# A change to a kernel

A Trainium2 kernel in raw Bass. Each change is traced through the code before it is run; then its result is given, and at the end why.

## The inputs

From the reference program:

~~~python
D_MODEL = 1024
BATCH = 1
SEQ = 256
DEPTH = 2
N_A_LAYERS = DEPTH // 2
N_B_LAYERS = DEPTH - N_A_LAYERS
SSM_EXPAND = 2
D_INNER = SSM_EXPAND * D_MODEL
SSM_HEAD_DIM = 64
SSM_HEADS = D_INNER // SSM_HEAD_DIM
SSM_GROUPS = 4
SSM_STATE = 128
CONV_WIDTH = 4
CHUNK = 256
CONV_DIM = D_INNER + 2 * SSM_GROUPS * SSM_STATE
SSM_IN_DIM = D_INNER + CONV_DIM + SSM_HEADS
MLA_HEADS = 16
QK_NOPE = 64
QK_ROPE = 32
V_HEAD = 64
Q_LORA = 384
KV_LORA = 256
ROPE_BASE = 10000.0
Q_BLOCK = 128
MLA_IN_DIM = Q_LORA + MLA_HEADS * V_HEAD
EPS = 1e-6
MIX_WIDTH = D_MODEL
ATT_WIDTH = MIX_WIDTH // 2
FOURIER_WIDTH = MIX_WIDTH - ATT_WIDTH
N_HEADS = 8
HEAD_DIM = ATT_WIDTH // (2 * N_HEADS)
V_HEAD_DIM = 2 * HEAD_DIM
N_FGROUPS = 4
FGROUP_DIM = FOURIER_WIDTH // N_FGROUPS
IN_COLS = 3 * ATT_WIDTH + FOURIER_WIDTH
D_FF = ((8 * D_MODEL + 3 * 256 - 1) // (3 * 256)) * 256
LN_EPS = 1e-5
SUBLN_EPS = 1e-5
ALPHA = (2.0 * DEPTH) ** 0.25
BETA = (8.0 * DEPTH) ** -0.25
LAMBDA_STD = 0.1
def setup_inputs(seed=0):
    out = dict(first_inputs(seed))
    for name, value in second_inputs(seed + 1).items():
        if name != "x":
            out[name + "_2"] = value
    return out
def setup_inputs(seed=0):
    import zlib
    import numpy as np
    out = dict(_drawn_inputs(seed))
    spreads = {}
    factors = {'g_pre': 4.7,
     'ssm_conv_b': 4.995,
     'ssm_g_out': 7.182,
     'kv_g_in': 8.0,
     'kv_g_latent': 8.0,
     'mla_g_q': 8.0,
     'g_final': 5.251,
     'ln_in_g_2': 5.166,
     'ln_in_b_2': 3.84,
     'lam_params_2': 2.725,
     'subln_g_2': 40.258,
     'b_f_2': 35.855,
     'ln1_g_2': 3.946,
     'ln1_b_2': 3.719,
     'ln2_g_2': 3.865,
     'ln2_b_2': 10.217}
    for name, (base, spread) in spreads.items():
        noise = np.random.default_rng([zlib.crc32(name.encode()), seed]).standard_normal(out[name].shape)
        drawn = base * np.exp(spread * noise) if base else spread * noise
        out[name] = __import__('jax').numpy.asarray(drawn.astype(out[name].dtype))
    for name, factor in factors.items():
        out[name] = (out[name] * factor).astype(out[name].dtype)
    return out
~~~

## The kernel

This version passes the check below. Parts that the changes do not touch are left out, as marked.

~~~python
import math
from contextlib import ExitStack
import numpy as np
import concourse.bass as bass
from concourse import mybir
F32 = mybir.dt.float32
F32R = mybir.dt.float32r
I32 = mybir.dt.int32
ACT = mybir.ActivationFunctionType
ALU = mybir.AluOpType
AX = mybir.AxisListType.X
P = 128
S = 256
T = S // P
# ... lines 15 to 17 left out
D_INNER, SSM_HEADS, SSM_GROUPS, SSM_STATE, SSM_HD = 2048, 32, 4, 128, 64
CONV_DIM, CONV_W = D_INNER + 2 * SSM_GROUPS * SSM_STATE, 4
HPG = SSM_HEADS // SSM_GROUPS
GW = D_INNER // SSM_GROUPS
# ... lines 22 to 34 left out
UW = 2048
RAW, SPL = 3, 4
# ... lines 37 to 50 left out
def unit_plan():
    plan = [("bc", i) for i in range(4)] + [("xs", i) for i in range(8)]
# ... lines 53 to 65 left out
    return plan
Z_SPLITS = {3: 2, 6: 3, 9: 4, 13: 5}
Z_LOWS = {4: 2, 8: 3, 11: 4, 15: 5}
# ... lines 69 to 85 stand in the diff
    GAINED["cq", _i] = ("g_pre1", 4 * _i, 4, Q_LORA)
for _i in range(4):
    GAINED["gate", _i] = ("g_pre1", 4 * (_i % 2), 4, 512)
UNITS = unit_plan()
NU = len(UNITS)
UNIT = {name: n for n, name in enumerate(UNITS)}
# ... lines 92 to 98 left out
def fourier_count(kind, g):
    return F_ORDER.index((kind, g)) + 1
def copied_count(g):
    return sum(1 for k_, _ in F_ORDER[:fourier_count("pq", g)] if k_ == "pq")
def fill_plan():
    plan = [(("x", j), "v") for j in range(4)]
    plan += [(("xs", i), "a") for i in range(8)]
    plan += [(("y", g, j), "v") for g in range(SSM_GROUPS) for j in range(2)]
# ... lines 107 to 126 left out
FILL = {name: n for n, (name, _) in enumerate(FILLS)}
# ... lines 128 to 146 left out
def build(nc, x, wstream, tables, vecs, rows, pos, wsmall, wf, params, out):
    with ExitStack() as ctx:
        def sb(name, shape, dt=F32):
            return ctx.enter_context(nc.sbuf_tensor(name, shape, dt))
        def sem(name):
            return ctx.enter_context(nc.semaphore(name))
        raw = sb("raw", [P, RAW, UW])
        whi = sb("whi", [P, SPL, UW], F32R)
        wlo = sb("wlo", [P, SPL, UW], F32R)
# ... lines 156 to 172 left out
        arena = sb("arena", [P, 13312])
        ps = ctx.enter_context(nc.psum_tensor("ps", [P, 8, 512], F32))
        G = [ps[:, i, :] for i in range(4)]
        X = [ps[:, 4 + i, :] for i in range(2)]
        TP = [ps[:, 6 + i, :] for i in range(2)]
        def bank_of(f):
            return (TP + X)[f] if f < 4 else TP[f % 2]
# ... lines 180 to 202 left out
        ncl, ex, earg = sp[2], sp[3], sp[4][:, 0:32]
# ... lines 204 to 215 left out
        zb = arena[:, 0:4096].rearrange("p (t c) -> p t c", t=T)
        xsb = arena[:, 4096:8192].rearrange("p (t c) -> p t c", t=T)
        cbm = arena[:, 8192:9728].rearrange("p (g c) -> p g c", g=SSM_GROUPS)
# ... lines 219 to 225 stand in the diff
        idr = sb("idr", [P, 32], F32R)
        idf = sb("idf", [P, P], F32R)
        later = sb("later", [P, S], F32R)
        wsm = arena[:, 4096:4608].rearrange("p (k c) -> p k c", k=KT)
        xn = arena[:, 0:2048].rearrange("p (t c) -> p t c", t=T)
        junk = arena[:, 8192:10240].rearrange("p (t c) -> p t c", t=T)
        xsf = arena[:, 1024:2048].rearrange("p (r k c) -> p r k c", r=2, k=2)
        conv = arena[:, 3072:4096].rearrange("p (r c) -> p r c", r=4)
        qb = arena[:, 0:3072].rearrange("p (t c) -> p t c", t=T)
        kb = arena[:, 3072:6144].rearrange("p (t c) -> p t c", t=T)
        vb = arena[:, 6144:8192].rearrange("p (t c) -> p t c", t=T)
        gb = arena[:, 8192:10240].rearrange("p (t c) -> p t c", t=T)
        xn1 = arena[:, 6144:8192].rearrange("p (t c) -> p t c", t=T)
        cn = arena[:, 10240:10752].rearrange("p (t c) -> p t c", t=T)
        qn = arena[:, 10752:11520].rearrange("p (t c) -> p t c", t=T)
        qkr = arena[:, 10240:11264].rearrange("p (r c) -> p r c", r=2)
        smr = arena[:, 11264:12032].rearrange("p (r c) -> p r c", r=2)
        ptr = arena[:, 12032:12800].rearrange("p (r c) -> p r c", r=2)
        rtmp = arena[:, 12800:13312]
        qkt = arena[:, 0:2048].rearrange("p (k c) -> p k c", k=8)
        v2 = arena[:, 2048:3072].rearrange("p (t c) -> p t c", t=T)
        u2 = arena[:, 3072:4096].rearrange("p (t c) -> p t c", t=T)
        cw = arena[:, 4096:5120].rearrange("p (q k) -> p q k", q=2)
        pqr = arena[:, 11776:12800].rearrange("p (r q k) -> p r q k", r=2, q=2)
        dpr = arena[:, 5120:7168].rearrange("p (r c t k) -> p r c t k", r=2, c=2, t=T)
        dar = arena[:, 7168:8192].rearrange("p (r t k) -> p r t k", r=2, t=T)
        dpt = arena[:, 8192:9216].rearrange("p (r k) -> p r k", r=2)
        dsr = arena[:, 9216:10240].rearrange("p (r t k) -> p r t k", r=2, t=T)
        od = arena[:, 10240:11264].rearrange("p (t c) -> p t c", t=T)
        osq = arena[:, 11264:11776]
        wfs = arena[:, 12800:13312]
        sgr = arena[:, 0:1024].rearrange("p (r t c) -> p r t c", r=2, t=T)
        hfr = arena[:, 1024:2048].rearrange("p (r t c) -> p r t c", r=2, t=T)
        xsum = arena[:, 2048:4096].rearrange("p (t c) -> p t c", t=T)
        ws_done, dt_t, narrow_out, krope_psum = (
            sem("ws_done"), sem("dt_t"), sem("narrow_out"), sem("krope_psum"))
        x_in = [sem(f"x_in{t}") for t in range(T)]
# ... lines 263 to 269 stand in the diff
        tp_v, tp_a = sem("tp_v"), sem("tp_a")
        dve_step, act_step, pool_step = sem("dve_step"), sem("act_step"), sem("pool_step")
        const_set = sem("const_set")
# ... lines 273 to 281 left out
        cb_psum, cb_done = sem("cb_psum"), sem("cb_done")
        clh_hi, clh_done, ex_done, bc_psum, e_done, m_done = (
            sem("clh_hi"), sem("clh_done"), sem("ex_done"), sem("bc_psum"), sem("e_done"), sem("m_done"))
        xdt_done, xe_done, int_psum, int_read = (
            sem("xdt_done"), sem("xe_done"), sem("int_psum"), sem("int_read"))
        y_head, dx_done, y_raw, z_copied, z_silu = (
            sem("y_head"), sem("dx_done"), sem("y_raw"), sem("z_copied"), sem("z_silu"))
# ... lines 289 to 315 left out
            def until(self, name, ahead=AHEAD):
                while self.n < min(UNIT[name] + 1 + ahead, NU):
                    self.one(self.n)
                    self.n += 1
        def made(eng, name):
            eng.wait_ge(w_used, UNIT[name] + 1)
# ... lines 322 to 325 left out
        def _(sp):
            def load(u, slot):
                sp.dma_start(raw[:, slot, :], wstream[bass.ds(u, 1)].rearrange("a p n -> p (a n)")
                             ).then_inc(w_loaded[slot], 16)
            for t in range(T):
                sp.dma_start(res[:, t, :], x[t * P:(t + 1) * P, :]).then_inc(x_in[t], 16)
            for u in range(RAW):
                load(u, u)
            rounds = (NU - RAW) // RAW
            with sp.Fori(0, rounds, 1) as i:
                for j in range(RAW):
                    sp.wait_ge(w_lo_v, i * RAW + (j + 1))
                    sp.wait_ge(w_lo_p, i * RAW + (j + 1))
                    load(i * RAW + (RAW + j), j)
            whole = RAW + rounds * RAW
            for u in range(whole, NU):
                sp.wait_ge(w_lo_v, u + 1 - RAW)
                sp.wait_ge(w_lo_p, u + 1 - RAW)
                load(u, u % RAW)
            last = 2 * DEPTH
            for t in range(T):
                for b in range(2):
                    sp.wait_ge(ln_done, 2 * T * last + 2 * t + b + 1)
                    c = slice(b * 512, (b + 1) * 512)
# ... lines 350 to 352 left out
        def _(pe):
            def unit_ready(name):
                u = UNIT[name]
                pe.wait_ge(w_lo_v, u + 1)
                pe.wait_ge(w_lo_p, u + 1)
                return u % SPL
            def first_half_ready(name):
                u = UNIT[name]
                pe.wait_ge(w_lo_v, u + 1)
                return u % SPL
            def rest_ready(name, end):
                if end > UW // 2:
                    pe.wait_ge(w_lo_p, UNIT[name] + 1)
            def tile_products(name, t, ah, al, kts, nks, width, banks, first, last):
                s = first_half_ready(name)
                wh = whi[:, s, 0:nks * width].rearrange("p (k c) -> p k c", k=nks)
# ... lines 369 to 371 left out
                for i, k in enumerate(kts):
# ... lines 373 to 377 left out
                    for b in range(nb):
                        c = slice(b * cw, (b + 1) * cw)
# ... lines 380 to 383 left out
                    for b in range(nb):
                        c = slice(b * cw, (b + 1) * cw)
# ... lines 386 to 388 left out
            def streamed(name, ah, al, kts, nks, width, banks, first, last):
                for t in range(T):
                    mm = tile_products(name, t, ah, al, kts, nks, width, banks[t], first, last)
                mm.then_inc(w_used, 1)
            def turned(name, ah, al, bank, when=None):
                s = first_half_ready(name)
                wh = whi[:, s, :].rearrange("p (k c) -> p k c", k=KT)
                wl = wlo[:, s, :].rearrange("p (k c) -> p k c", k=KT)
                for c in range(2):
                    o = bank[:, c * S:(c + 1) * S]
                    cc = slice(c * P, (c + 1) * P)
# ... lines 400 to 410 left out
                mm.then_inc(w_used, 1)
# ... lines 412 to 430 left out
            def keep_busy(bank, n):
                for _ in range(n):
                    pe.matmul(bank, ones[:, :], ones[:, :].unsqueeze(1).to_broadcast([P, 4, P]),
                              start=True, stop=True)
            def narrow_turn(bank, c0):
                for t in range(T):
                    tr = pe.matmul(bank[:, c0 + t * 32:c0 + (t + 1) * 32], cumt[:, t * P:(t + 1) * P],
# ... lines 438 to 444 stand in the diff
                for j in range(4):
                    bank = bank_of(FILL["x", j])
                    for k in range(2):
# ... lines 448 to 451 left out
            keep_busy(G[3], 3)
# ... lines 453 to 460 left out
            def group_products(g):
                if g < 2:
                    pe.wait_ge((cum_done, clh_done)[g], 1)
                else:
                    pe.wait_ge(cb_done, g - 1)
# ... lines 466 to 472 left out
            for i in range(12):
                if i >= 4:
                    pe.wait_ge(conv_done, 2 * (i - 3))
                name = ("bc", i) if i < 4 else ("xs", i - 4)
# ... lines 477 to 505 left out
            def z_piece(q, k):
                c, i, t = q // 4, q // 2 % 2, q % 2
                if k == 0 and i == 0:
                    if c == 0:
                        pe.wait_ge(conv_done, 2 * (9 + t))
                    elif c < 3:
                        pe.wait_ge(z_copied, T * (c - 1) + t + 1)
                    else:
                        pe.wait_ge(y_raw, T * 2 + t + 1)
                bank = G[t] if c < 3 else G[2 + t]
                s = unit_ready(("z", 2 * c + i))
                wh = whi[:, s, :].rearrange("p (k c) -> p k c", k=4)
                wl = wlo[:, s, :].rearrange("p (k c) -> p k c", k=4)
                h_ = ahi[:, 4 * i + k, t * P:(t + 1) * P]
                l_ = alo[:, 4 * i + k, t * P:(t + 1) * P]
                pe.matmul(bank, h_, wh[:, k, :], start=(i == 0 and k == 0), stop=False,
                          skip_group_check=True)
                pe.matmul(bank, h_, wl[:, k, :], start=False, stop=False, skip_group_check=True)
                mm = pe.matmul(bank, l_, wh[:, k, :], start=False, stop=(i == 1 and k == 3),
                               skip_group_check=True)
                if t == 1 and k == 3:
                    mm.then_inc(w_used, 1)
# ... lines 528 to 546 stand in the diff
                          start=True, stop=False, skip_group_check=True)
                for j in range(2):
                    mm = pe.matmul(bank[:, j * S:(j + 1) * S],
# ... lines 550 to 567 stand in the diff
                m = mring[:, h % MR, :]
                o = slice(h % HPG * SSM_HD, (h % HPG + 1) * SSM_HD)
                xc = slice(h * SSM_HD, (h + 1) * SSM_HD)
                b0, b1 = YB[g % 2]
# ... lines 572 to 575 left out
            def y_turn(g):
                pe.wait_ge(y_raw, T * SSM_GROUPS)
# ... lines 578 to 589 left out
            for p in range(PAIRS):
                if p % 4 == INTER_AT:
                    inter(p // 4)
                if p + 2 < PAIRS:
# ... lines 594 to 603 left out
            pe.wait_ge(m_done, PAIRS)
            pe.wait_ge(int_read, SSM_GROUPS)
            y_turn(1)
            def half_products(name, t, b, ah, al, kts, bank, first, last):
                s_ = first_half_ready(name)
                c = slice(b * 512, (b + 1) * 512)
                for i, k in enumerate(kts):
                    rest_ready(name, (i + 1) * D)
                    wh = whi[:, s_, i * D:(i + 1) * D][:, c]
# ... lines 613 to 620 left out
            def acc_tail(stage, names, n0, ah_of, between):
# ... lines 622 to 624 left out
                for t, b, n in order:
# ... lines 626 to 632 left out
                    if t == 1 and b == 1:
                        mm.then_inc(w_used, 1)
                    elif n == last:
                        mm.then_inc(acc_psum, 1)
            def acc_units(stage, names, ah_of, first_wait, skew, between):
# ... lines 638 to 640 left out
                for n, (name, kts, ready) in enumerate(names[:whole]):
# ... lines 642 to 661 left out
            def banks_free():
                pe.wait_ge(y_raw, T * SSM_GROUPS)
# ... lines 664 to 679 left out
            for t in range(T):
# ... lines 681 to 686 left out
                else:
                    mm.then_inc(w_used, 1)
            narrow(X[0][0:64, 0:S], ahi, alo, 64).then_inc(ckv_psum, 1)
            cq_tile(0, 1).then_inc(w_used, 1)
            pe.wait_ge(narrow_out, 2)
            narrow_turn(X[1], 0).then_inc(krope_psum, 1)
            cq_tile(1, 1).then_inc(w_used, 1)
# ... lines 694 to 707 left out
            def part(n):
# ... lines 709 to 749 left out
                if last:
                    mm.then_inc(w_used, 1)
# ... lines 752 to 805 left out
            def o_half(q, t, b):
# ... lines 807 to 813 left out
                if (t, b) == (1, 1):
                    mm.then_inc(w_used, 1)
# ... lines 816 to 854 left out
            def lead_units(names, fills, banks, acc):
                for t in range(T):
                    pe.wait_ge(acc_read, 4 * acc + 2 * (t + 1))
                    for i, name in enumerate(names):
# ... lines 859 to 864 left out
                        if t == T - 1:
                            mm.then_inc(w_used, 1)
            for l in range(DEPTH):
# ... lines 868 to 878 left out
                v_products(0, 1).then_inc(w_used, 1)
                v_products(1, 0).then_inc(lead_t0, 1)
                v_products(1, 1).then_inc(w_used, 1)
                turned(("qk", l, 0), ahi, alo, G[0])
                turned(("qk", l, 2), ahi, alo, G[1])
                def side_piece(n):
# ... lines 885 to 908 left out
                    if done:
                        mm.then_inc(w_used, 1)
# ... lines 911 to 972 left out
                for h in range(NH + 1):
# ... lines 974 to 979 left out
                    for kind, g in fourier_steps(h):
                        fourier(kind, g)
# ... lines 982 to 987 left out
                def w_o_half(i, t, b):
# ... lines 989 to 991 left out
                    if (t, b) == (1, 1):
                        mm.then_inc(w_used, 1)
                for kind, g in fourier_steps(NH + 1):
                    fourier(kind, g)
                w_o_half(2, 0, 0)
                for kind, g in fourier_steps(NH + 2):
                    fourier(kind, g)
# ... lines 999 to 1049 left out
        def _(act):
            step = [0]
            def link(ins):
                step[0] += 1
                ins.then_inc(act_step, 1)
                act.wait_ge(act_step, step[0])
            def split_one(u):
                act.wait_ge(w_loaded[u % RAW], 16 * (u // RAW + 1))
                if u >= SPL:
                    act.wait_ge(w_used, u - SPL + 1)
                if UNITS[u] in GAINED:
                    gain, g0, n, w = GAINED[UNITS[u]]
                    for k in range(n):
                        c = slice(k * w, (k + 1) * w)
                        ins = act.activation(whi[:, u % SPL, c], raw[:, u % RAW, c], ACT.Identity,
# ... lines 1065 to 1071 stand in the diff
                n = r.stop - r.start
                if k == 2:
                    act.wait_ge(r_final, T)
# ... lines 1075 to 1094 left out
            def halves_hi(name, dst, k0, gain=None, n=2, also=None):
# ... lines 1096 to 1098 left out
                if gain is None:
                    ins = act.copy(dst[:, k0:k0 + n, :], bank[:, 0:n * S].rearrange("p (k c) -> p k c", k=n))
# ... lines 1101 to 1106 left out
            def tile_hi(name, t):
                for b in range(2):
                    f = FILL[(*name, t, b)]
                    act.wait_ge(tp_full, f + 1)
                    act.copy(ahi[:, 4 * b:4 * b + 4, t * P:(t + 1) * P],
                             TP[f % 2].rearrange("p (k c) -> p k c", k=4)).then_inc(tp_hi, 1)
# ... lines 1113 to 1115 left out
            split.until(("bc", 0), 0)
# ... lines 1117 to 1120 left out
            def dt_row_out():
                act.wait_ge(dt_t, 1)
                act.copy(cumt[:, :], X[0][0:64, 0:S]).then_inc(narrow_out, 1)
# ... lines 1124 to 1134 left out
            def last_taps(i):
                made(act, ("bc", i) if i < 4 else ("xs", i - 4))
# ... lines 1137 to 1153 left out
            def xs_out(i):
                f = FILL["xs", i]
                act.wait_ge(tp_full, f + 1)
                act.copy(xsb[:, :, i * S:(i + 1) * S], TP[f % 2].rearrange("p (t c) -> p t c", t=T)
                         ).then_inc(tp_a, 1)
            for i in range(12):
                split.until(("bc", i) if i < 4 else ("xs", i - 4))
# ... lines 1161 to 1167 left out
                if i == CUM_AT + 1:
                    act.wait_ge(cumt_psum, 1)
                    act.copy(clh[0:64, :], X[1][0:64, 0:S]).then_inc(clh_hi, 1)
# ... lines 1171 to 1178 left out
            def z_copy(c):
                made(act, ("z", 2 * c + 1))
                for t in range(T):
# ... lines 1182 to 1188 stand in the diff
                        e_ = bank[:, j * S + t * P:j * S + (t + 1) * P]
                        ins = act.activation(e_, e_, ACT.Exp, bias=ncl[:, t * 32 + h:t * 32 + h + 1])
                ins.then_inc(e_done, 1)
            act.wait_ge(cb_psum, SSM_GROUPS)
            act.activation(ex[:, 0:32], earg, ACT.Exp)
            act.activation(ex[:, 32:64], clx[:, 1, 0, :], ACT.Exp).then_inc(ex_done, 1)
# ... lines 1195 to 1200 left out
            for p in range(2, PAIRS):
# ... lines 1202 to 1239 left out
            act.wait_ge(y_raw, T * SSM_GROUPS)
# ... lines 1241 to 1252 left out
            act.copy(cumt[:, :], X[0][0:64, 0:S]).then_inc(narrow_out, 1)
# ... lines 1254 to 1264 left out
            def kv_out(hg, t, bank):
# ... lines 1266 to 1268 left out
                act.copy(kd[:, :, 0:NOPE], src[:, :, 0:NOPE])
                act.copy(vd, src[:, :, NOPE:NOPE + VH]).then_inc(kv_read, 1)
# ... lines 1271 to 1275 left out
            def uq_out(c, t, bank):
                act.copy(qb[:, t, c * 512:(c + 1) * 512], bank).then_inc(uq_read, 1)
# ... lines 1278 to 1286 left out
            def mla_qk(h):
# ... lines 1288 to 1291 left out
                act.copy(qkr[0:QKD, h % 2, :], TP[f % 2][0:QKD, :]).then_inc(tp_a, 1)
# ... lines 1293 to 1343 left out
            for l in range(DEPTH):
# ... lines 1345 to 1350 left out
                for q in range(2):
                    act.wait_ge(f_fold, 2 * l + q + 1)
                    act.copy(cw[:, q, :], X[q]).then_inc(cw_done, 1)
# ... lines 1354 to 1383 left out
                def fourier_out(kind, g):
                    act.wait_ge(f_full, 2 * NG * l + fourier_count(kind, g))
# ... lines 1386 to 1393 left out
                def diff_pt_out(h):
# ... lines 1395 to 1398 left out
                    act.copy(dpt[:, h % 2, :], TP[f % 2]).then_inc(tp_a, 1)
                probs(0)
                probs(1)
                for h in range(NH + 1):
# ... lines 1403 to 1416 left out
                    if h == 5:
                        made(act, ("vu", l, 3))
                        for t in range(T):
                            act.copy(u2[:, t, :], G[t]).then_inc(u_done, 1)
                    if h in D_SPLITS:
                        split.until((D_SPLITS[h][0], l, D_SPLITS[h][1]))
                for h in (NH + 1, NH + 2):
                    for kind, g in fourier_steps(h):
                        fourier_out(kind, g)
# ... lines 1426 to 1452 left out
        def _(dve):
            step = [0]
            def link(ins):
                step[0] += 1
                ins.then_inc(dve_step, 1)
                dve.wait_ge(dve_step, step[0])
            def split_one(u):
                dve.wait_ge(w_hi, u + 1)
                if UNITS[u] in GAINED:
                    gain, g0, n, w = GAINED[UNITS[u]]
                    for k in range(n):
                        c = slice(k * w, (k + 1) * w)
                        ins = dve.scalar_tensor_tensor(wlo[:, u % SPL, c], raw[:, u % RAW, c],
                                                       vcol(gain, g0 + k), whi[:, u % SPL, c].bitcast(F32),
                                                       ALU.mult, ALU.subtract)
                        if k * w < UW // 2 <= (k + 1) * w:
                            ins.then_inc(w_lo_v, 1)
                    ins.then_inc(w_lo_p, 1)
                    return
                c = slice(0, UW // 2)
                dve.tensor_tensor(wlo[:, u % SPL, c], raw[:, u % RAW, c],
                                  whi[:, u % SPL, c].bitcast(F32), ALU.subtract).then_inc(w_lo_v, 1)
                if u >= UNIT[WHOLE_FROM]:
                    if u == UNIT[WHOLE_FROM]:
                        dve.wait_ge(w_lo_p, u)
                    c = slice(UW // 2, UW)
                    dve.tensor_tensor(wlo[:, u % SPL, c], raw[:, u % RAW, c],
                                      whi[:, u % SPL, c].bitcast(F32), ALU.subtract).then_inc(w_lo_p, 1)
# ... lines 1481 to 1498 left out
                    dve.wait_ge(rs_done, T * n + t + 1)
                    dve.tensor_scalar(dst(t), src(t), rstd[:, 2 * n + t:2 * n + t + 1], None,
                                      ALU.mult).then_inc(xn_done, 1)
# ... lines 1502 to 1507 stand in the diff
                halves_lo(("x", j), ahi, alo, 2 * j, ("g_pre0", 2 * j))
            def trig_first():
                dve.wait_ge(pos_in, 16)
# ... lines 1511 to 1517 left out
                link(dve.tensor_scalar(turns, ang, 1.0 / (2 * math.pi), magic, ALU.mult, ALU.add))
# ... lines 1519 to 1522 left out
                link(dve.scalar_tensor_tensor(red, turns, -c1, ang, ALU.mult, ALU.add))
                link(dve.scalar_tensor_tensor(red, turns, -c2, red, ALU.mult, ALU.add))
                link(dve.scalar_tensor_tensor(red, turns, -c3, red, ALU.mult, ALU.add))
                dve.tensor_scalar(red, red, math.pi, -math.pi, ALU.min, ALU.max).then_inc(trig_pre, 1)
            def lam_first():
                lp = rowv("lam").rearrange("p (l f k) -> p l f k", l=DEPTH, f=4)
                for l in range(DEPTH):
                    for c in range(2):
                        link(dve.tensor_tensor(osq[:, 0:HD], lp[:, l, 2 * c, :], lp[:, l, 2 * c + 1, :],
                                               ALU.mult))
                        link(dve.tensor_reduce(lamv[:, 2 * l + c:2 * l + c + 1], osq[:, 0:HD], AX, ALU.add))
                dve.tensor_copy(lamv[:, 12:13], lamv[:, 0:1]).then_inc(lam_pre, 1)
            def trig_second():
                dve.wait_ge(trig_sin, 1)
                link(dve.tensor_tensor(trig[:, 4, :, :], trig[:, 3, :, :], trig[:, 3, :, :], ALU.mult))
                dve.tensor_scalar(trig[:, 4, :, :], trig[:, 4, :, :], -2.0, 1.0, ALU.mult, ALU.add
                                  ).then_inc(trig_done, 1)
                dve.wait_ge(lam_exp, 1)
                for l in range(DEPTH):
                    link(dve.tensor_scalar(lamv[:, 8 + l:9 + l], lamv[:, 5 + 2 * l:6 + 2 * l],
                                           lamv[:, 4 + 2 * l:5 + 2 * l], -lambda_init(l),
                                           ALU.subtract, ALU.add))
                    dve.tensor_scalar(vcol("subln", 2 * l, 2), vcol("subln", 2 * l, 2), 1.0 - lambda_init(l),
                                      None, ALU.mult)
            def dt_first():
                dve.wait_ge(row_in, 16)
                dve.wait_ge(dt_psum, 1)
                for t in range(T):
                    ins = dve.tensor_tensor(sp[2][:, t * 32:(t + 1) * 32], X[1][:, t * 32:(t + 1) * 32],
                                            rowv("dt_bias"), ALU.add)
# ... lines 1553 to 1556 left out
            def dt_ratio():
                dve.wait_ge(dt_exp, 1)
                link(dve.tensor_scalar(s1, e, 2.0, None, ALU.add))
# ... lines 1560 to 1563 left out
            def dt_series():
                for k in (15, 13, 11, 9):
                    link(dve.scalar_tensor_tensor(ac, ac, 1.0 / k, s2, ALU.add, ALU.mult))
            def dt_second():
                for k in (7, 5, 3):
                    link(dve.scalar_tensor_tensor(ac, ac, 1.0 / k, s2, ALU.add, ALU.mult))
                link(dve.scalar_tensor_tensor(ac, ac, 1.0, s1, ALU.add, ALU.mult))
                link(dve.scalar_tensor_tensor(dt, ac, 2.0, dt, ALU.mult, ALU.add))
# ... lines 1572 to 1577 left out
            def convolve(i):
                dve.wait_ge(tap_done, 2 * i + 2)
                for k in (2, 1, 0):
                    for n in (2 * i, 2 * i + 1):
# ... lines 1582 to 1586 left out
                        dve.scalar_tensor_tensor(acc, src, vcol("conv_w", CONV_W * ct + k), acc,
                                                 ALU.mult, ALU.add
                                                 ).then_inc(conv_step if k else conv_done, 1)
            def decay_inputs():
# ... lines 1591 to 1601 left out
                dve.tensor_copy(clh[64:P, :], ident[64:P, 0:1].to_broadcast([64, S]))
# ... lines 1603 to 1607 left out
            def group_masks(g):
                dve.wait_ge(cb_psum, g + 1)
                dve.tensor_tensor(cbm[:, g, :], X[g % 2][:, 0:384], const("mask3"), ALU.mult
                                  ).then_inc(cb_done, 1)
            for i in range(12):
                split.until(("bc", i) if i < 4 else ("xs", i - 4))
# ... lines 1614 to 1624 left out
                if i == CUM_AT + 1:
                    decay_lows()
                if i in (CB_AT, CB_AT + 1):
# ... lines 1628 to 1634 stand in the diff
                    dve.wait_ge(y_head, 2 * p + 2 - MR)
                r = 2 * p % MR
                m = mring[:, r:r + 2, :].rearrange("p j (t c) -> p j t c", t=T)
# ... lines 1638 to 1657 stand in the diff
            mixw(0)
            mixw(1)
            split.until(("z", 1))
            for p in range(PAIRS):
                if p >= 2:
                    mixw(p)
                if p % 4 == INTER_AT + 1:
# ... lines 1665 to 1669 left out
            y_out(SSM_GROUPS - 1)
            def gate_y(g):
                c = slice(g * GW, (g + 1) * GW)
                for t in range(T):
                    dve.wait_ge(z_silu, T * g + t + 1)
                    dve.wait_ge(y_raw, T * g + t + 1)
                    dve.tensor_tensor(zb[:, t, c], zb[:, t, c], xsb[:, t, c], ALU.mult
                                      ).then_inc(y_gated, 1)
            def norm_y(g):
                c = slice(g * GW, (g + 1) * GW)
# ... lines 1680 to 1707 left out
            def add_half(n, t, b, name, scale, dst):
# ... lines 1709 to 1712 left out
                c = slice(b * 512, (b + 1) * 512)
                dve.scalar_tensor_tensor(dst[:, t, c], res[:, t, c], scale, acc_bank(n, t, b), ALU.mult, ALU.add
                                         ).then_inc(acc_read, 1)
            def tile_lo(name, t):
                for b in range(2):
                    f = FILL[(*name, t, b)]
                    dve.wait_ge(tp_hi, HI_COUNT[f])
                    a = (slice(None), slice(4 * b, 4 * b + 4), slice(t * P, (t + 1) * P))
                    dve.tensor_tensor(alo[a], TP[f % 2].rearrange("p (k c) -> p k c", k=4),
# ... lines 1722 to 1739 left out
            for t in range(T):
                kc = slice(t * ROPE, (t + 1) * ROPE)
# ... lines 1742 to 1774 left out
            for t in range(T):
                kd = kb[:, t, :].rearrange("p (h w) -> p h w", w=QKD)
                kr = krope[:, t * ROPE:(t + 1) * ROPE].rearrange("p (h w) -> p h w", h=1)
                dve.tensor_copy(kd[:, :, NOPE:QKD], kr.to_broadcast([P, MH, ROPE])).then_inc(k_rope, 1)
# ... lines 1779 to 1802 left out
            def mla_pt_out(h):
# ... lines 1804 to 1807 left out
                dve.tensor_copy(ptr[:, h % 2, :], TP[f % 2][:, 0:384]).then_inc(tp_v, 1)
# ... lines 1809 to 1813 left out
            def gate_second(t):
                dve.wait_ge(gate_tanh, t + 1)
                c = gb[:, t, 512:1024]
                dve.scalar_tensor_tensor(c, c, 1.0, G[2 + t], ALU.add, ALU.mult).then_inc(gate_done, 1)
# ... lines 1818 to 1872 left out
            def stretch(n, t):
                dve.wait_ge(ln_rs, T * n + t + 1)
                for b in range(2):
                    c = slice(b * 512, (b + 1) * 512)
                    dve.scalar_tensor_tensor(res[:, t, c], xsum[:, t, c], rstd[:, 30 + t:31 + t],
                                             par[:, (n + 1) % 2, 1, c], ALU.mult, ALU.add).then_inc(ln_done, 1)
# ... lines 1879 to 1913 left out
            for l in range(DEPTH):
# ... lines 1915 to 1953 left out
                for h in range(NH + 1):
                    if h + 1 < NH:
                        scores_max(2 * h + 2)
                    for kind, g in fourier_steps(h):
                        if kind == "fy":
# ... lines 1959 to 1967 left out
                for t in range(T):
                    dve.wait_ge(do_psum, NH * (l + 1))
                    o_ = od[:, t, :].rearrange("p (h w) -> p h w", w=VD)
                    link(dve.tensor_tensor(
                        o_, G[2 + t].rearrange("p (h w) -> p h w", w=VD),
                        drc.rearrange("p (h c t) -> p h c t", c=2, t=T)[:, :, 0, t].unsqueeze(2).to_broadcast([P, NH, VD]), ALU.mult))
                    link(dve.tensor_tensor(osq, od[:, t, :], od[:, t, :], ALU.mult))
                    dve.tensor_reduce(oss[:, NH * t:NH * t + NH], osq.rearrange("p (h w) -> p h w", w=VD),
                                      AX, ALU.add).then_inc(do_ss, 1)
                for t in range(T):
                    o_ = od[:, t, :].rearrange("p (h w) -> p h w", w=VD)
                    dve.wait_ge(do_rs, T * l + t + 1)
                    dve.tensor_tensor(
                        o_, o_, ors[:, NH * t:NH * t + NH].unsqueeze(2).to_broadcast([P, NH, VD]),
# ... lines 1982 to 2044 left out
        def _(pool):
            step = [0]
            def link(ins):
                step[0] += 1
                ins.then_inc(pool_step, 1)
                pool.wait_ge(pool_step, step[0])
# ... lines 2051 to 2056 stand in the diff
                                   whi[:, u % SPL, c].bitcast(F32), ALU.subtract).then_inc(w_lo_p, 1)
            split = Splitter(pool, split_one)
            def root(n, width, tiles=range(T)):
                for t in tiles:
                    pool.wait_ge(sq_done, T * n + t + 1)
                    c = slice(2 * n + t, 2 * n + t + 1)
                    link(pool.tensor_scalar(ssq[:, c], ssq[:, c], 1.0 / width, EPS, ALU.mult, ALU.add))
                    pool.tensor_tensor(rstd[:, c], ssq[:, c], neghalf[:, 0:1], ALU.pow
                                       ).then_inc(rs_done, 1)
            def root_ln(n, tiles=range(T)):
                for t in tiles:
                    pool.wait_ge(ln_mv, T * n + t + 1)
                    c = slice(30 + t, 31 + t)
                    pool.tensor_tensor(rstd[:, c], mv[:, 2 * t + 1:2 * t + 2], neghalf[:, 0:1], ALU.pow
# ... lines 2071 to 2077 stand in the diff
                                    vcol("kv_g", 0, KT).unsqueeze(2).to_broadcast([P, KT, 32]), ALU.mult))
            wsm4 = wsm.rearrange("p k (a c) -> p k a c", a=2)
            link(pool.tensor_copy(wst4[:, :, :, 0, :], wsm4))
            pool.tensor_tensor(wst4[:, :, :, 1, :], wsm4, wst4[:, :, :, 0, :].bitcast(F32),
                               ALU.subtract).then_inc(ws_done, 1)
            def by_head(ap):
                return ap.rearrange("p (h w) -> p h w", w=SSM_HD)
            def per_head(col):
                return col.unsqueeze(2).to_broadcast([P, HPG, SSM_HD])
            def inputs_of(g):
# ... lines 2088 to 2091 left out
                if g >= 2:
                    pool.wait_ge(y_raw, T * (g - 1))
                    pool.wait_ge(int_psum, g - 1)
                c = slice(g * GW, (g + 1) * GW)
                for t in range(T):
                    pool.tensor_tensor(by_head(dxr[:, g % 2, t, :]), by_head(xsb[:, t, c]),
                                       per_head(rowv("d_skip")[:, g * HPG:(g + 1) * HPG]), ALU.mult
                                       ).then_inc(dx_done, 1)
                for t in range(T):
                    pool.wait_ge(dx_done, T * g + t + 1)
                    pool.tensor_tensor(by_head(xsb[:, t, c]), by_head(xsb[:, t, c]),
                                       per_head(dt[:, t * 32 + g * HPG:t * 32 + (g + 1) * HPG]), ALU.mult
                                       ).then_inc(xdt_done, 1)
                pool.wait_ge(xdt_done, T * g + 1)
                pool.tensor_tensor(by_head(xer[:, g % 2, :]), by_head(xsb[:, 0, c]),
                                   per_head(ex[:, g * HPG:(g + 1) * HPG]), ALU.mult).then_inc(xe_done, 1)
            for i in range(12):
                split.until(("bc", i) if i < 4 else ("xs", i - 4))
# ... lines 2110 to 2117 left out
            for g in range(SSM_GROUPS):
# ... lines 2119 to 2123 left out
            for t in range(T):
                pool.wait_ge(sq_done, T * N_F + t + 1)
                a = ssq[:, 2 * N_F + t:2 * N_F + t + 1]
                pool.tensor_scalar(a, a, LN_EPS / D, LN_EPS * EPS, ALU.mult, ALU.add).then_inc(rs_done, 1)
                root_ln(0, (t,))
            for l in range(DEPTH):
                for t in range(T):
                    pool.wait_ge(do_ss, T * l + t + 1)
                    a = oss[:, NH * t:NH * t + NH]
                    link(pool.tensor_scalar(a, a, 1.0 / VD, LN_EPS, ALU.mult, ALU.add))
# ... lines 2134 to 2138 left out
for _f, (_name, _by) in enumerate(FILLS):
# ... lines 2140 to 2167 left out
def kernel(**inputs):
# ... lines 2169 to 2177 left out
    for n, name in enumerate(UNITS):
        kind, i = name[0], name[-1]
        if kind in ("bc", "xs"):
            a = tiles(w_in, 0, 8, D_INNER + (D_INNER if kind == "bc" else 0) + 256 * i, 256)
# ... lines 2182 to 2236 left out
    for name, a in arrays.items():
        a = np.ascontiguousarray(a)
        feeds[f"in_{name}"] = a
        args.append(nc.dram_tensor(f"in_{name}", a.shape, mybir.dt.from_np(a.dtype),
                                   kind="ExternalInput").ap())
# ... lines 2242 to 2245 left out
~~~

## The check

Each version is built for the chip and then run in the instruction-level simulator with its race detector on. The run must end, and the outputs must be finite and agree with the reference within bounds. A version can fail by a data race, a semaphore race, a deadlock, NaN or inf, wrong values, a read of memory that it has not written, or a refusal by the build. The simulator fills memory that was never written with NaN and refuses most reads of bytes that still belong to an earlier tile. The race detector takes semaphore waits and drains, with what follows from them, as order. Queue order serves between TensorE's matmuls and transposes, except in the row-tile case below; on another engine it does not order a compute instruction's write after an earlier compute instruction's read, whatever the distance. It also counts as data races, when nothing orders them, two engines on one PSUM bank and 32-partition quadrant, reads included; two matmuls from different row tiles of one tiling mode into one bank and quadrant; and two Pool instructions in which different Q7 cores both read or both write the same 16 partitions, the cores being counted from each operand's start partition. A wait on an engine's compute instruction covers its earlier compute instructions. Most reads of SBUF or PSUM bytes last written under another tensor's name are refused, padding included.

## Change 1, to the kernel above

~~~diff
--- before.py
+++ after.py
@@ -69,17 +69,7 @@
 Z_COPY_AT = 8
 PAIRS = SSM_HEADS // 2
 MR = 6
-INTER_AT = 1
-def score_bank_uses():
-    uses = [("pair", 0), ("pair", 1)]
-    for p in range(PAIRS):
-        if p % 4 == INTER_AT:
-            uses += [("inter", p // 4)]
-        if p + 2 < PAIRS:
-            uses += [("pair", p + 2)]
-    return uses
-X_USES = score_bank_uses()
-X_USE = {use: n for n, use in enumerate(X_USES)}
+INTER_AT = 2
 WHOLE_FROM = ("ssm_out", 1)
 GAINED = {("ckv", 0): ("kv_g", 0, 8, KV_LORA)}
 for _i in range(2):
@@ -219,7 +209,6 @@
         bct = arena[:, 9728:11776].rearrange("p (k c) -> p k c", k=8)
         mring = arena[:, 9728:9728 + MR * S].rearrange("p (r c) -> p r c", r=MR)
         xer = arena[:, 11264:12288].rearrange("p (r c) -> p r c", r=2)
-        yin = arena[:, 12288:12800]
         dxr = par[:, 1].rearrange("p r (t c) -> p r t c", t=T)
         cumt = sb("cumt", [64, S])
         clh = sb("clh", [P, S], F32R)
@@ -263,7 +252,7 @@
         ident_in, tab_in, vec_in, wf_in = sem("ident_in"), sem("tab_in"), sem("vec_in"), sem("wf_in")
         row_in, pos_in, wsm_in = sem("row_in"), sem("pos_in"), sem("wsm_in")
         w_loaded = [sem(f"w_loaded{i}") for i in range(RAW)]
-        w_hi, w_lo_v, w_lo_p, w_used = sem("w_hi"), sem("w_lo_v"), sem("w_lo_p"), sem("w_used")
+        first_rest, w_hi, w_lo_v, w_lo_p, w_used = sem("first_rest"), sem("w_hi"), sem("w_lo_v"), sem("w_lo_p"), sem("w_used")
         par_in = [sem("par_in0"), sem("par_in1")]
         tp_full = sem("tp_full")
         tp_hi = sem("tp_hi")
@@ -438,7 +427,7 @@
                                    const("ident2")[0:64, :], start=True, stop=True, skip_group_check=True)
                 return tr
             pe.wait_ge(const_set, 1)
-            keep_busy(G[3], 7)
+            keep_busy(G[3], 5)
             pe.wait_ge(ident_in, 16)
             for t in range(T):
                 pe.wait_ge(xn_done, t + 1)
@@ -528,19 +517,14 @@
             def z_half(q):
                 for k in range(4):
                     z_piece(q, k)
-            def score_bank(use):
-                n = X_USE[use]
-                if n < 2:
-                    pe.wait_ge(cb_done, 3 + n)
+            def score_bank(p):
+                if p < 2:
+                    pe.wait_ge(cb_done, 3 + p)
                 else:
-                    kind, i = X_USES[n - 2]
-                    if kind == "pair":
-                        pe.wait_ge(m_done, i + 1)
-                    else:
-                        pe.wait_ge(int_read, i + 1)
-                return X[n % 2]
+                    pe.wait_ge(m_done, p - 1)
+                return X[p % 2]
             def cum_rows(p):
-                bank = score_bank(("pair", p))
+                bank = score_bank(p)
                 if p == 0:
                     pe.wait_ge(clh_done, 1)
                 pe.matmul(bank, idf[:, :], later[:, :].unsqueeze(1).to_broadcast([P, 2, S]),
@@ -550,18 +534,21 @@
                                    idr[:, 2 * p + j:2 * p + j + 1].to_broadcast([P, P]), clh[:, :],
                                    start=False, stop=True, skip_group_check=True)
                 mm.then_inc(bc_psum, 1)
+            YB = [[G[2], G[3]], [TP[0], TP[1]]]
             def inter(g):
-                bank = score_bank(("inter", g))
+                if g >= 1:
+                    pe.wait_ge(y_raw, T * g)
                 pe.wait_ge(xe_done, g + 1)
-                pe.matmul(bank, cbm[:, g, P:S], xer[:, g % 2, :], start=True, stop=True
+                pe.matmul(YB[(g + 1) % 2][0], cbm[:, g, P:S], xer[:, g % 2, :], start=True, stop=True
                           ).then_inc(int_psum, 1)
-            YB = [[G[2], G[3]], [TP[0], TP[1]]]
             def scan_head(h):
                 g = h // HPG
                 if h % HPG == 0:
                     pe.wait_ge(xdt_done, T * (g + 1))
                     if g == 0:
                         pe.wait_ge(conv_done, 24)
+                    if g >= 1:
+                        pe.wait_ge(int_read, g)
                     if g >= 2:
                         pe.wait_ge(y_raw, T * (g - 1))
                 pe.wait_ge(m_done, h // 2 + 1)
@@ -1065,7 +1052,8 @@
                                              scale=vcol(gain, g0 + k))
                     ins.then_inc(w_hi, 1)
                 else:
-                    act.copy(whi[:, u % SPL, :], raw[:, u % RAW, :]).then_inc(w_hi, 1)
+                    c = slice(0, UW // 2 if u == 0 else UW)
+                    act.copy(whi[:, u % SPL, c], raw[:, u % RAW, c]).then_inc(w_hi, 1)
             split = Splitter(act, split_one)
             def load_par(k):
                 r = (slice(0, 1), slice(1, 3), slice(3, 5), slice(5, 7), slice(7, 9), slice(9, 11))[k]
@@ -1182,7 +1170,7 @@
                     act.copy(zb[:, t, c * GW:(c + 1) * GW], G[t]).then_inc(z_copied, 1)
             def decays(p):
                 act.wait_ge(bc_psum, p + 1)
-                bank = X[X_USE["pair", p] % 2]
+                bank = X[p % 2]
                 for j in range(2):
                     h = 2 * p + j
                     for t in range(T):
@@ -1502,6 +1490,8 @@
             dve.memset(ones[:, :], 1.0)
             dve.memset(neghalf[:, :], -0.5).then_inc(const_set, 1)
             scale_rows(N_X, lambda t: xn[:, t, :], lambda t: res[:, t, :])
+            dve.wait_ge(w_loaded[0], 16)
+            dve.tensor_copy(whi[:, 0, UW // 2:UW], raw[:, 0, UW // 2:UW]).then_inc(first_rest, 1)
             split.until(("bc", 0), 0)
             dve.wait_ge(vec_in, 16)
             for j in range(4):
@@ -1628,7 +1618,7 @@
                     group_masks(2 * (i - CB_AT))
                     group_masks(2 * (i - CB_AT) + 1)
             def pair_bank(p):
-                return X[X_USE["pair", p] % 2].rearrange("p (j t c) -> p j t c", j=2, t=T)
+                return X[p % 2].rearrange("p (j t c) -> p j t c", j=2, t=T)
             def mixw(p):
                 dve.wait_ge(e_done, p + 1)
                 if p >= MR // 2:
@@ -1638,20 +1628,20 @@
                 c = cbm[:, p // 4, :].rearrange("p (b c) -> p b c", b=3)[:, 0:3:2, :]
                 dve.tensor_tensor(m, pair_bank(p), c.unsqueeze(1).to_broadcast([P, 2, T, P]), ALU.mult
                                   ).then_inc(m_done, 1)
+            YB = ((G[2], G[3]), (TP[0], TP[1]))
             def carry(g):
                 dve.wait_ge(ex_done, 1)
                 dve.wait_ge(int_psum, g + 1)
-                bank = X[X_USE["inter", g] % 2]
-                dve.tensor_tensor(yin.rearrange("p (h w) -> p h w", w=SSM_HD),
-                                  bank.rearrange("p (h w) -> p h w", w=SSM_HD),
-                                  ex[:, 32 + g * HPG:32 + (g + 1) * HPG].unsqueeze(2).to_broadcast(
-                                      [P, HPG, SSM_HD]), ALU.mult).then_inc(int_read, 1)
+                bank = YB[(g + 1) % 2][0]
+                b_ = bank.rearrange("p (h w) -> p h w", w=SSM_HD)
+                link(dve.tensor_tensor(b_, b_, ex[:, 32 + g * HPG:32 + (g + 1) * HPG].unsqueeze(2).to_broadcast(
+                    [P, HPG, SSM_HD]), ALU.mult))
+                dve.wait_ge(dx_done, T * (g + 1))
+                dve.tensor_tensor(dxr[:, g % 2, 1, :], bank, dxr[:, g % 2, 1, :], ALU.add).then_inc(int_read, 1)
                 dve.wait_ge(int_read, g + 1)
-                dve.wait_ge(dx_done, T * (g + 1))
-                link(dve.tensor_tensor(dxr[:, g % 2, 1, :], dxr[:, g % 2, 1, :], yin, ALU.add))
             def y_out(g):
                 dve.wait_ge(y_head, (g + 1) * HPG)
-                b = ((G[2], G[3]), (TP[0], TP[1]))[g % 2]
+                b = YB[g % 2]
                 for t in range(T):
                     dve.tensor_tensor(xsb[:, t, g * GW:(g + 1) * GW], b[t], dxr[:, g % 2, t, :], ALU.add
                                       ).then_inc(y_raw, 1)
@@ -2051,6 +2041,8 @@
             def split_one(u):
                 if u >= UNIT[WHOLE_FROM]:
                     return
+                if u == 0:
+                    pool.wait_ge(first_rest, 1)
                 pool.wait_ge(w_hi, u + 1)
                 c = slice(UW // 2, UW)
                 pool.tensor_tensor(wlo[:, u % SPL, c], raw[:, u % RAW, c],
@@ -2071,7 +2063,7 @@
                                        ).then_inc(ln_rs, 1)
             pool.wait_ge(const_set, 1)
             root(N_X, D)
-            split.until(("bc", 0), 0)
+            split.until(("bc", 0), 1)
             pool.wait_ge(wsm_in, 16)
             pool.wait_ge(vec_in, 16)
             link(pool.tensor_tensor(wsm[:, :, 32:64], wsm[:, :, 32:64],
~~~

### Trace

1. Hunks in order.
   - `INTER_AT` goes from 1 to 2, and `X_USES`/`X_USE` are removed.
   - `yin` (arena 12288:12800) is removed.
   - Semaphore `first_rest` is added.
   - The first `keep_busy` goes from 7 to 5.
   - `score_bank(p)` returns `X[p % 2]` with waits on `cb_done` or `m_done`.
   - `inter(g)` writes `YB[(g + 1) % 2][0]` after `y_raw`. `scan_head` gains a wait on `int_read`.
   - ACT copies only the first half of unit 0, and `decays` uses `X[p % 2]`.
   - DVE copies the second half of unit 0 into `whi` and increments `first_rest`.
   - `pair_bank` changes likewise. `carry` scales in place in PSUM and then adds into `dxr`. `y_out` uses the named `YB`.
   - Pool waits on `first_rest` for unit 0 and splits units 0 and 1 before `ws_done`.

2. Score banks. Is X[p % 2] free for `cum_rows(p)`?
   - p=0 waits `cb_done` 3, so masks 0 and 2 have read X[0]. p=1 waits 4, so X[1] is read.
   - p=2 waits `m_done` 1, so pair 0 is read. p=9 waits 8, so pair 7 is read. p=15 waits 14, so pair 13 is read.
   - `mixw` follows `e_done`, so the ACT exponentials of the same bank are covered as well. ACT, DVE and PE all take p % 2, so the three agree.
   - After the loop, `pe.wait_ge(m_done, PAIRS)` guards the later uses of X.

3. Intermediate product banks: g=0 TP[0], g=1 G[2], g=2 TP[0], g=3 G[2], issued at p=2, 6, 10, 14.
   - For g=0 there is no `y_raw` wait. Could ACT still be reading a transposed xs tile in TP[0]? At p=0 PE has passed `cum_rows(2)`, which waits `m_done` 1. That needs `e_done` 1 from `decays(0)`, which ACT issues after the convolution loop; a wait on an ACT instruction covers its earlier ones, here only the `xs_out` calls ahead of `decays(0)`. The exact lines of the last `xs_out` are left out; one that stands behind `decays(0)` is not covered by this chain.
   - g=1 waits `y_raw` 2: `y_out(0)` has read G[2] and G[3]. g=2 waits 4, when TP is read. g=3 waits 6, when G[2] is read again.

4. Overwrite by the next group. Head 8 (p=4) enters TP[0] after `int_read` 1, set by the second instruction of `carry(0)`. Head 16 (p=8) enters G[2] after `int_read` 2 and `y_raw` 2. Head 24 (p=12) enters TP[0] after `int_read` 3 and `y_raw` 4. No TensorE write meets the DVE read and write of the bank. The product is one complete matmul, consumed before group products start, so cleared bits lose nothing.

5. The z products also use G[2]: for c=3, `bank = G[2 + t]` after only `y_raw, T * 2 + t + 1`, which is 5 for t=0. Before the change G[2] was idle then; now `inter(3)` and `carry(3)` use it at p=14 and p=15. Does a wait cover `carry(3)`?
   - `m_done` 16 does not, since `mixw(15)` precedes `carry(3)` on DVE.
   - The z piece also calls `unit_ready(("z", 6))`, which waits `w_lo_v` for that unit. The table `Z_LOWS = {4: 2, 8: 3, 11: 4, 15: 5}` puts the lows of z unit 5 at p=15 as the last in the loop, so z 6 is split by DVE no earlier than there. The carry test is the first thing after `mixw(p)`, with the remaining loop lines behind it.
   - The increment for z 6 thus comes from a DVE instruction later than `carry(3)`, and waiting on it covers the carry. The exact loop lines are left out, so some risk stays. `y_turn` waits `y_raw` 8, which lies after `carry(3)` too.

6. Does the loop stall? `carry(g)` runs on DVE at p=4g+3.
   - `carry(0)` needs `int_psum` 1 from PE p=2. `mixw(3)` needs `cum_rows(3)` from PE p=1. PE p=4 then waits `int_read` 1, which is available.
   - `inter(1)` at PE p=6 waits `y_raw` 2. `cum_rows(7)` was issued at p=5, so DVE can run `mixw` through 7. `mixw(7)` needs `y_head` 10, and heads through 11 were issued by p=5. `y_out(0)` needs `y_head` 8, from p=3. It must stand before `carry(1)` on DVE; its line is left out.
   - `inter(3)` at p=14 needs `y_raw` 6, from heads 16 to 23, done at p=11.
   - Pool `inputs_of(2)` waits `y_raw` 2 and `int_psum` 1; `inputs_of(3)` waits 4 and 2. Both precede PE p=12. No cycle shows.

7. `carry` operands. The first instruction has one PSUM input, one SBUF input and fp32 PSUM output. The second has `bank` in PSUM and `dxr` in SBUF. The Trainium skill's PSUM page allows VectorE at most one PSUM tensor input and 4-byte writes; both hold. `link` waits `dve_step` between them. `dx_done` T*(g+1) orders Pool's write and its read of xsb for both tiles. The final `int_read` wait orders the `dxr` write before `y_out(g)`. The sum is still raw product times decay plus the skip term, in tile 1.

8. Unit 0. ACT copies columns 0:1024 and increments `w_hi`. DVE waits `w_loaded[0]` 16 and copies 1024:2048 with the same value and F32R output. Pool waits `first_rest` 1 and `w_hi` 1 before its half. Can PE read the second half of `whi` before it is written? PE waits `w_lo_v` 1, set by DVE after the copy, which covers it even if `rest_ready` comes later. The raw slot reload waits `w_lo_v` 1, covering the DVE read, so `w_loaded[0]` cannot rise again before the new wait. The slot's next write at unit 4 waits `w_used` 1.

9. DVE's new wait sits after `scale_rows`. It needs only an input DMA, so `xn_done` and the fills are not held by a cycle.

10. Pool's `split.until(("bc", 0), 1)` now needs `w_hi` 2 before `ws_done`. ACT's prologue splits only unit 0. Does ACT reach unit 1 without the dt product? The prologue copies x fills, which need PE, DVE and the earlier `root(N_X, D)` only. `split.until` at i=0 with AHEAD of at least one gives unit 1. `dt_row_out`, which waits `dt_t`, is a helper defined ahead of that loop, and its call is left out. A call before the loop would close a cycle, but no printed line shows one. On PE, whether ws_done is awaited before i=0 does not matter to ACT's unit 1, since SPL is 4 and no `w_used` is needed.

11. `keep_busy(G[3], 5)` just drops two dummy products in a bank later started afresh. `yin` has no remaining printed use; removing it shrinks live arena space. Both `YB` names are defined before the functions that use them are called.

12. Weighing. No printed line gives a fault. The riskiest access is z chunk 3 writing G[2] near `carry(3)`, closed by `unit_ready(("z", 6))` through `w_lo_v`. Next is Pool's earlier wait for unit 1, which could only hang if ACT waited for dt before its loop. The version is expected to pass.

Verdict before the run: it passes the check (chance of passing: 80 in 100).

### Result

The version failed with a data race.

~~~text
PsumBankConflict: PSUM bank conflict (core 0): PE WRITE(ps) and the earlier DVE READ(ps) both use PSUM bank 2, partitions 0-31, and nothing orders them: the earlier instruction is DVE instruction #172 and engine PE is only synchronized with DVE instructions through #170.
Prior Instruction I-7914 : DVE TensorTensor wait:S[dx_done]>=8 out=[dt.float32@par_set+3584:[[4096, 128], [1, 512]]] in=[dt.float32@ps_set+1024:[[4096, 128], [1, 512]], dt.float32@par_set+3584:[[4096, 128], [1, 512]]] op=AluOpType.add  update:S[int_read]++1
Current Instruction I-1311 :  PE Matmult wait:S[w_lo_p]>=19 out=[dt.float32@ps_set+1024:[[4096, 128], [1, 512]]] in=[dt.float32r@whi_set+4096:[[8192, 128], [1, 512]], dt.float32r@ahi_set:[[2048, 128], [1, 128]]] start_tensor_calc=True stop_tensor_calc=False tile_size=(128, 128) tile_position=(0, 0) 
~~~

## Trying a fix

PE I-1311 writes bank 2, `G[2]`, beside DVE #172, I-7914, the second instruction of `carry(3)`. Its `whi` offset 4096 is slot 2, unit 18, `("z", 6)`; with `ahi` offset 0 and a start flag it is `z_piece(12, 0)`. The new `YB[(g + 1) % 2][0]` put group 3's product there. `y_raw` 5 belongs to group 2, and `w_lo_v` and `w_lo_p` 19 only bring unit 18's lows. Step 5 assumed those lows follow `carry(3)`; PE knows DVE only through #170, likely `mixw(15)`, so they do not. The later `int_read` wait stands after the loop, too late. The repair must order chunk 3 after both carry instructions. `int_read` 4 does so, in `z_piece` where the bank is taken. `scan_head` already has its `int_read` wait for the other groups.

~~~diff
--- before.py
+++ after.py
@@ -502,4 +502,5 @@
                     else:
                         pe.wait_ge(y_raw, T * 2 + t + 1)
+                        pe.wait_ge(int_read, SSM_GROUPS)
                 bank = G[t] if c < 3 else G[2 + t]
                 s = unit_ready(("z", 2 * c + i))
~~~

`int_read` 4 comes from `carry(3)`'s last reader of `G[2]`, so both accesses are ordered before the z write. The risk is a stall: `carry(3)` needs `inter(3)`, which the message shows already ran, `mixw(15)`, likely already awaited, and `dx_done` 8, behind which head 24's `xdt_done` stands. None needs a later PE instruction. A hidden second fault, in the unit 0 or Pool changes or the left-out lines, remains the main risk. Chance of passing: 86 in 100.

The patched version passed the check.

The run confirms that the `int_read` wait closes the race and that no stall or second fault appears; the patched version was not run on a chip. It cures the fault and keeps the change whole. It gives up only starting z chunk 3 before `carry(3)` is done, which the shared bank forbids anyway. The wait for t=1 adds no order, since t=0 has already waited. `mixw(15)` as #170 remains a guess at left-out lines.

## Why change 1 failed

The deciding rule is in the message and in the Trainium skill's PSUM page: a TensorE write and a VectorE read on one bank and quadrant need ordering. By that page an overlap on a chip raises a collision error and can give wrong data. An early matmul would also destroy the product. No chip run shows it.

Before the change the product and the carry used an X bank. `G[2]` was then last read by `y_out(2)`, so the wait on `y_raw` was enough.

The trace in hindsight. Step 5 found the place and then closed it wrongly: "z 6 is split by DVE no earlier than there". It took `15: 5` in `Z_LOWS` as the moment when unit 5 and its followers are split. But `until` runs to `UNIT[name] + 1 + ahead`, so a call naming an earlier z unit can already split z 6. The value of `AHEAD` and the loop's calls are left out, but the message shows the order: PE has waited for unit 18's lows and still knows DVE only through #170, before `carry(3)`'s last instruction #172. Step 10 itself relied on such a lead for unit 1.

Step 5 had already seen that neither `y_raw` 5 nor `m_done` 16 covers `carry(3)`. That gap was real and should have stood as the finding.

Step 4's "No TensorE write meets the DVE read and write of the bank" is also false: it checked scan heads only. Step 12 named the right access but repeated the false closure.

To carry over. When a temporary product moves to another PSUM bank, list every later access to that bank from another engine and require a wait that covers the new last use: its own increment, or one that is ordered after it. A wait on weights whose split may come before that use does not cover it.
